# A change to a kernel

A Trainium2 kernel in raw Bass. Each change is traced through the code before it is run; then its result is given, and at the end why.

## The inputs

From the reference program:

~~~python
D_MODEL = 1024
BATCH = 1
SEQ = 512
DEPTH = 2
CHUNK = 64
Q_BLOCK = 128
PLE_DIM = 256
MIX_WIDTH = D_MODEL // 2
POOL_WINDOWS = (2, 4, 8, 16)
POOL_GROUPS = len(POOL_WINDOWS)
POOL_GROUP_DIM = MIX_WIDTH // POOL_GROUPS
CONV_WIDTH = 3
ATTN_HEADS = 4
ATTN_HEAD_DIM = MIX_WIDTH // (2 * ATTN_HEADS)
ATTN_V_DIM = 2 * ATTN_HEAD_DIM
ATTN_QK_WIDTH = ATTN_HEADS * 2 * ATTN_HEAD_DIM
ATTN_V_WIDTH = ATTN_HEADS * ATTN_V_DIM
N_BRANCHES = 3
D_IN = 4 * MIX_WIDTH + 2 * ATTN_QK_WIDTH + ATTN_V_WIDTH + N_BRANCHES * D_MODEL
D_FF = 4 * D_MODEL
EPS = 1e-6
NEG_INF = -1e30
DEPTH_2 = 1
ROPE_THETA = 500000.0
NEG = -1e30
MLA_HEADS = 8
MLA_NOPE = 64
MLA_ROPE = 32
MLA_QK = MLA_NOPE + MLA_ROPE
MLA_V = 64
MLA_Q_LORA = 768
MLA_KV_LORA = 256
NSA_HEADS = 8
NSA_KV_GROUPS = 2
NSA_REP = NSA_HEADS // NSA_KV_GROUPS
NSA_HEAD = 64
NSA_ROT = NSA_HEAD // 4
CMP_LEN = 32
CMP_STRIDE = 16
CMP_HIDDEN = 256
SEL_LEN = 64
SEL_TOP = 8
SEL_Q_BLOCK = 64
WINDOW = 256
N_NSA_BRANCH = 3
N_BRANCH = 2
def setup_inputs(seed=0):
    out = dict(first_inputs(seed))
    for name, value in second_inputs(seed + 1).items():
        if name != "x":
            out[name + "_2"] = value
    return out
def setup_inputs(seed=0):
    import zlib
    import numpy as np
    out = dict(_drawn_inputs(seed))
    spreads = {}
    factors = {'lam_q1': 6.374,
     'lam_q2': 4.282,
     'norm_ple_g': 3.674,
     'ada_b_2': 7.103,
     'norm1_gain_2': 8.0,
     'mla_q_a_gain_2': 8.0,
     'mla_w_q_b_2': 7.754,
     'mla_kv_a_gain_2': 22.473,
     'mla_q_gain_2': 8.0,
     'mla_k_gain_2': 8.0,
     'nsa_q_gain_2': 8.0,
     'nsa_kc_gain_2': 8.0,
     'nsa_ks_gain_2': 35.486,
     'nsa_kw_gain_2': 30.709,
     'cmp_pos_k_2': 8.0,
     'cmp_w1_k_2': 8.0,
     'cmp_w2_k_2': 8.0,
     'cmp_pos_v_2': 8.0,
     'cmp_w1_v_2': 4.433,
     'cmp_w2_v_2': 3.607,
     'norm2_gain_2': 8.0}
    for name, (base, spread) in spreads.items():
        noise = np.random.default_rng([zlib.crc32(name.encode()), seed]).standard_normal(out[name].shape)
        drawn = base * np.exp(spread * noise) if base else spread * noise
        out[name] = __import__('jax').numpy.asarray(drawn.astype(out[name].dtype))
    for name, factor in factors.items():
        out[name] = (out[name] * factor).astype(out[name].dtype)
    return out
~~~

## The kernel

This version passes the check below. Parts that the changes do not touch are left out, as marked.

~~~python
import math
from contextlib import ExitStack
import numpy as np
import concourse.bass as bass
from concourse import mybir
P = 128
S = 512
D = 1024
KT = D // P
DEPTH = 2
QB = S // P
UNIT = 2048
# ... lines 13 to 21 left out
def stages():
    out = []
    for l in range(DEPTH):
        out += [(f"qk{l}", 4, 2), (f"v{l}", 2, 2), (f"gate_b{l}", 4, 2), (f"conv_in{l}", 6, 2),
                (f"pool_in{l}", 2, 2), (f"out_b{l}", 2, 4), (f"gate_a{l}", 4, 2), (f"out_a{l}", 2, 4),
                (f"gate_c{l}", 4, 2), (f"out_c{l}", 2, 4), (f"w_o{l}", 4, 2), (f"mlp{l}", 32, 2),
# ... lines 28 to 34 stand in the diff
ALONG = {0: ("gate_b0", 0), 1: ("gate_b1", 0), DEPTH: ("gate_mla1", 2), DEPTH + 1: ("gate_nsa1", 2)}
def bank_table():
# ... lines 37 to 43 stand in the diff
    return banks, turns
def stream_table():
    table, n, g = {}, 0, 0
    for name, units, tiles in stages():
        table[name] = (n, g, units, tiles)
        n, g = n + units, g + units * tiles
# ... lines 50 to 56 left out
def vec_table():
    w = []
    for l in range(DEPTH):
# ... lines 60 to 69 left out
def program(nc, weights, ada, c_row_d, vecs_d, consts_d, x_t, p_t, pool_w, cmp_w1, cmp_w2, positions, out):
    F32, F32R, I32 = mybir.dt.float32, mybir.dt.float32r, mybir.dt.int32
    ALU, ACT, AX = mybir.AluOpType, mybir.ActivationFunctionType, mybir.AxisListType
    ST, NU = stream_table()
    BANK, TURN = bank_table()
    VT, NV = vec_table()
    CT, NCOL = const_table()
    ctx = ExitStack()
    with ctx:
# ... lines 79 to 89 left out
            gate = place.enter_context(nc.sbuf_tensor("gate", [P, KT, S], F32))
            merged = place.enter_context(nc.sbuf_tensor("merged", [P, KT, S], F32))
        f_hi = sb("f_hi", [P, KT, S], F32R)
        f_lo = sb("f_lo", [P, KT, S], F32R)
        with ExitStack() as place:
            yq = place.enter_context(nc.sbuf_tensor("yq", [P, KT, S], F32))
        y_hi = sb("y_hi", [P, 4, S], F32R)
        y_lo = sb("y_lo", [P, 4, S], F32R)
# ... lines 98 to 121 left out
        psum = ctx.enter_context(nc.psum_tensor("ps", [P, 8, S], F32))
        ps = [psum[:, i, :] for i in range(8)]
# ... lines 124 to 138 left out
        def V(name, k=0, r=slice(0, P)):
            at, _ = VT[name]
# ... lines 141 to 152 left out
        class Counts:
# ... lines 154 to 163 left out
            def leave(self, turns):
                _, per, before = self.open.pop()
# ... lines 166 to 180 left out
        def evacuated(g, off4=0):
            return bank_free(g), TURN[g] + 1 + off4
        def bank(g):
            return ps[BANK[g]]
# ... lines 185 to 219 left out
        def nsa_steps():
# ... lines 221 to 231 left out
            for t in range(4):
                heads = (t, t + 4)
                for b in range(QB):
# ... lines 235 to 245 left out
                    out.append(dict(
# ... lines 247 to 251 left out
                        first=False, last=True, opens=False, closes=b == QB - 1, **base))
# ... lines 253 to 255 left out
        ATTENTION = [diff_steps()] * DEPTH + [mla_steps(), nsa_steps()]
        def applied(which, s):
            done = [x for a in ATTENTION[:which] for x in a] + ATTENTION[which][:max(0, s + 1)]
            return sum(x["kind"] != "cmp" for x in done)
        MC = [sum(len(x["sets"]) for a in ATTENTION[:i] for x in a) for i in range(len(ATTENTION) + 1)]
        def pieces(which):
# ... lines 262 to 272 stand in the diff
                return out
# ... lines 274 to 280 stand in the diff
        def probs(which, m):
            return pads[:, m % 4, 0:S]
        def score_bank(m):
            return ps[2 + m % 4]
        def both_scores(s):
            return psum[:, 2 + 2 * (s % 2):4 + 2 * (s % 2), :]
        def turned_to(s, j, diff):
            return pT[s % 2] if diff else (pT[0], pT[1], T[2], T[3])[2 * (s % 2) + j]
        def turns(which, s):
            return sum(1 if x["kind"] == "diff" else 2 for x in ATTENTION[which][:s])
        TURNS = [sum(turns(w, len(ATTENTION[w])) for w in range(i)) for i in range(len(ATTENTION) + 1)]
        def turn_bank(which, s, j):
            return ps[6] if which < DEPTH else ps[(6, 1)[(turns(which, s) + j) % 2]]
# ... lines 294 to 313 left out
        def _(sp):
# ... lines 315 to 324 left out
            def unit(n, off2=0):
                sp.wait_ge(sem("lo_made"), n - 1 + 2 * off2)
                src = weights[n] if isinstance(off2, int) else weights[n + 2 * off2]
                sp.dma_start(raw[n % 2][:, :], src).then_inc(*inc(loaded(n)))
# ... lines 329 to 344 left out
            for t in range(KT):
                sp.wait_ge(*evacuated(g_last + t))
                sp.dma_start(out[t], h[:, t, :]).then_inc(sem("stored"), 16)
            sp.wait_ge(sem("stored"), 16 * KT)
        @block.gpsimd
        def _(pool):
# ... lines 351 to 390 left out
        def _(act):
            c = Counts()
            def split(n, g, off2=0, off4=0):
                if n >= NU:
                    return
                act.wait_ge(*loaded(n, off2))
                if n >= 2:
                    act.wait_ge(*tile_done(g - 1, off4))
                act.activation(w_hi[n % 2][:, :], raw[n % 2][:, :], ACT.Copy).then_inc(sem("hi_made"), 1)
            def x_high(dst, src, **kw):
                act.wait_ge(*c.next("value_made"))
                act.activation(dst, src, kw.pop("func", ACT.Copy), **kw).then_inc(sem("xhi_made"), 1)
            def run(name, tile, per=None, loop=False, first=0, last=None):
                n0, g0, units, tpu = ST[name]
                last = units if last is None else last
                def body(u, off2, off4):
                    n, g = n0 + u, g0 + u * tpu
                    split(n + 1, g, off2, off4)
                    for j in range(tpu):
                        tile(u * tpu + j, g + j, off4, 4 * off4 if not isinstance(off4, int) else 0)
                if not loop:
                    for u in range(first, last):
                        body(u, 0, 0)
                    return
                with act.Fori(0, units // 2) as i:
                    c.enter(i, per or {})
                    for u in range(2):
                        body(u, i, i * (tpu // 2))
                    c.leave(units // 2)
# ... lines 420 to 431 left out
            def gained(dst, k, gain, *ready):
                if ready:
                    act.wait_ge(*ready)
                act.activation(dst[:, k, :], h[:, k, :], ACT.Copy, scale=gain).then_inc(sem("xhi_made"), 1)
            def norm_high(shift=None, dst=a_hi):
                for k in range(KT):
                    if shift is None:
                        x_high(dst[:, k, :], T[2 + k % 2][:, :])
                    else:
                        x_high(a_hi[:, k, :], T[2 + k % 2][:, :], func=ACT.Identity,
                               bias=mod[:, shift + k:shift + k + 1])
# ... lines 443 to 450 stand in the diff
                        exp(s, j, x)
                def exp(s, j, x):
                    m = 2 * s + j
# ... lines 454 to 463 left out
                def copy(s, j, x):
# ... lines 465 to 470 left out
                    else:
                        dst, src = turned_to(s, j, diff)[:, 0:x["w"]], bk[:, 0:x["w"]]
                    act.activation(dst, src, ACT.Copy).then_inc(sem("pT_made"), 1)
# ... lines 474 to 476 left out
                exps(1)
                if between:
                    between(1)
# ... lines 480 to 501 stand in the diff
                src = bank(g)[:, :] if isinstance(to, int) else bank(g)[:, :].unsqueeze(1)
                act.activation(dst, src, ACT.Tanh, scale=0.5).then_inc(bank_free(g), 1)
            def to_gate_times(t, g):
                act.wait_ge(*evacuated(g))
                act.activation(gate[:, t, :], gate[:, t, :], ACT.Tanh, scale=0.5).then_inc(sem("gated"), 1)
            def run_tokens(name, tile, first=None):
                n0, g0, units, _ = ST[name]
                for p in range(units // 2):
                    split(n0 + 2 * p + 1, g0 + 4 * p)
                    if p == 0 and first:
                        first()
                    if n0 + 2 * p + 2 < NU:
                        act.wait_ge(*loaded(n0 + 2 * p + 2))
                        act.wait_ge(*c.next("half_done"))
                        act.activation(w_hi[n0 % 2][:, :], raw[n0 % 2][:, :], ACT.Copy).then_inc(sem("hi_made"), 1)
                    for t in range(QB):
                        tile(4 * p + t, g0 + 4 * p + t)
            def nothing(t, g, off4, to):
# ... lines 520 to 531 left out
            for k in range(KT):
                act.wait_ge(sem(f"h_loaded{k - k % 2}"), 16)
                gained(a_hi, k, V("mix0", k))
                if k < 4:
                    at = slice(k * S, (k + 1) * S)
                    act.wait_ge(*quarter_loaded(k))
                    act.activation(w_hi[0][:, at], raw[0][:, at], ACT.Copy).then_inc(quarter_high(k)[0], 1)
# ... lines 539 to 544 left out
            for l in range(DEPTH):
# ... lines 546 to 552 left out
                def qk(i, g):
                    act.wait_ge(*tile_done(g))
                    act.activation(T[i % 2][:, :], bank(g)[:, :], ACT.Square).then_inc(sem("squares_made"), 1)
# ... lines 556 to 558 left out
                    if i == 0:
                        act.wait_ge(*c.next("norm_spread"))
                        act.activation(spread, ps[7][:, :], ACT.Copy).then_inc(sem("r_spread"), 1)
# ... lines 562 to 609 left out
                n0, g0, _, _ = ST[f"mlp{l}"]
                def up(ch):
                    for i in range(2):
                        load_ada(ada_index(l, False, ch, i))
                        for u in range(2):
                            split(n0 + u + 1, g0 + 2 * u, 4 * ch + i, 4 * ch + i)
                            if isinstance(ch, int) and ch == i == u == 0:
                                norm_std()
                                act.wait_ge(*c.next("norm_spread"))
                                act.activation(spread, ps[7][:, :], ACT.Copy).then_inc(sem("r_spread"), 1)
                            for j in range(2):
                                t = 2 * u + j
                                act.wait_ge(*evacuated(g0 + t, 4 * ch + i))
# ... lines 623 to 648 left out
                for t in range(2):
                    act.activation(y_hi[:, t, :], pads[:, 2 + t, 0:S], ACT.Copy).then_inc(sem("xhi_made"), 1)
# ... lines 651 to 653 left out
                def projected(t, g, off4, to):
# ... lines 655 to 657 left out
                    act.activation(proj[:, t, :], bank(g)[:, :], ACT.Copy).then_inc(bank_free(g), 1)
                run(f"ple_proj{l}", projected)
                act.wait_ge(*c.next("norm_spread"))
                act.activation(spread, ps[7][:, :], ACT.Copy).then_inc(sem("r_spread"), 1)
                def ple(t, g, off4, to):
                    act.wait_ge(*evacuated(g))
# ... lines 664 to 670 left out
            act.wait_ge(sem("ple_added"), 8 * DEPTH)
# ... lines 672 to 674 left out
            def lora_in(t, g, off4, to):
# ... lines 676 to 678 left out
                act.activation(T[t % 2][:, :], bank(g)[:, :], ACT.Square).then_inc(sem("squares_made"), 1)
# ... lines 680 to 686 left out
            def misc(t, g, off4, to):
                act.wait_ge(*tile_done(g))
                act.activation(pads[0:56, 2, 0:S], bank(g)[0:56, :], ACT.Copy).then_inc(bank_free(g), 1)
# ... lines 690 to 706 left out
            def next_high(n):
                act.wait_ge(*loaded(n))
                act.wait_ge(*c.next("half_done"))
                act.activation(w_hi[n % 2][:, :], raw[n % 2][:, :], ACT.Copy).then_inc(sem("hi_made"), 1)
            n, g, _, _ = ST["mla_kv"]
# ... lines 712 to 725 left out
            n, g, _, _ = ST["mla_q0"]
# ... lines 727 to 731 left out
            n, g, _, _ = ST["gate_mla0"]
            g = ST["mla_q2"][1]
            for t in range(QB):
                act.wait_ge(*tile_done(g + t))
                if t >= 1:
                    act.wait_ge(*evacuated(g + t - 1))
# ... lines 738 to 744 left out
            n, g, _, _ = ST["gate_mla0"]
# ... lines 746 to 756 left out
            def turned(i):
                act.wait_ge(*c.next("turned"))
                at, bk = slice(i % 4 * P, i % 4 * P + P), by_four(ps[6 + i % 2][:, :])
                if i < 4:
                    act.activation(qt[:, :, at], bk, ACT.Copy, scale=scaled[:, 5:6]).then_inc(sem("qk_made"), 1)
                else:
                    act.activation(kt[:, 0, at], bk[:, 0, :], ACT.Copy, scale=V("nsa_ks"))
                    act.activation(kt[:, 1, at], bk[:, 1, :], ACT.Copy, scale=V("nsa_kw")).then_inc(sem("qk_made"), 1)
# ... lines 765 to 780 left out
            def compressed():
# ... lines 782 to 785 left out
                act.activation(kt[r, 2, 256:384], ps[5][r, 0:P], ACT.Copy).then_inc(sem("vc_made"), 1)
                act.wait_ge(sem("kc_summed"), 1)
                act.activation(std(0)[r, 0:2], ss(0)[r, 0:2], ACT.Sqrt, scale=1.0 / 64, bias=C("eps", r))\
                    .then_inc(sem("kc_std"), 1)
            run_tokens("nsa_kv", lambda t, g: nsa_block(4 + t, g), first=compressed)
            turned(6)
            turned(7)
# ... lines 793 to 799 stand in the diff
                    split(n2 + 1, g2)
                to_gate(i, g2 + i, 0, 0)
            attention(DEPTH + 1, nsa_gates)
            run("out_nsa", merged_high)
            run("w_out", lambda t, g, off4, to: square(t, *evacuated(g)))
            norm_std()
            norm_high(shift=24)
            for ch, tiles in enumerate(CHUNKS_2):
                def up(t, g, off4, to):
                    if t % 2 == 0:
                        act.wait_ge(*tile_done(g, off4))
                        act.activation(T[0][:, :], bank(g)[:, :], ACT.Tanh, scale=0.5)\
                            .then_inc(sem("ff_tanh"), 1)
                    else:
                        u = t // 2
                        x_high(f_hi[:, u, :] if isinstance(to, int) else f_hi[:, bass.ds(u + 2 * off4, 1), :],
# ... lines 816 to 819 left out
        def _(dve):
            c = Counts()
            def seq(ins, tile=None):
                if tile is not None:
                    dve.wait_ge(*evacuated(tile))
# ... lines 825 to 827 left out
            def split(n, off2=0):
                if n >= NU:
                    return
                dve.wait_ge(sem("hi_made"), n + 1 + 2 * off2)
                dve.tensor_tensor(w_lo[n % 2][:, :], raw[n % 2][:, :], w_hi[n % 2][:, :].bitcast(F32), ALU.subtract).then_inc(sem("lo_made"), 1)
            def x_low(dst, src, hi, tile=None):
                dve.wait_ge(*c.next("xhi_made"))
                ins = dve.tensor_tensor(dst, src, hi.bitcast(F32), ALU.subtract)
                if tile is None:
                    x_done(ins)
                else:
                    ins.then_inc(bank_free(tile[0]), 1)
                    dve.wait_ge(*evacuated(*tile))
# ... lines 841 to 843 left out
            def run(name, tile, per=None, loop=False):
                n0, g0, units, tpu = ST[name]
                def body(u, off2, off4):
                    n, g = n0 + u, g0 + u * tpu
                    split(n + 1, off2)
                    for j in range(tpu):
                        tile(u * tpu + j, g + j, off4, 4 * off4 if not isinstance(off4, int) else 0)
                if not loop:
                    for u in range(units):
                        body(u, 0, 0)
                    return
                with dve.Fori(0, units // 2) as i:
                    c.enter(i, per or {})
                    for u in range(2):
                        body(u, i, i * (tpu // 2))
                    c.leave(units // 2)
            def run_tokens(name, tile, first=None):
                n0, g0, units, _ = ST[name]
# ... lines 862 to 929 left out
            def gate_times(t, g):
                dve.wait_ge(*tile_done(g))
                dve.tensor_tensor(gate[:, t, :], bank(g)[:, :], spread, ALU.mult).then_inc(bank_free(g), 1)
            def gated(n):
                return lambda: dve.wait_ge(sem("gated"), 8 * n)
            def attention(which, between=None):
                steps = ATTENTION[which]
                layer = which
                diff = steps[0]["kind"] == "diff"
# ... lines 939 to 964 left out
                def weigh(s):
# ... lines 966 to 995 left out
                    for j in range(2):
                        p = probs(which, 2 * s + j)[:, 0:w]
                        weighed = c.next("att_made")
                        if "gate" in x:
                            ins = dve.tensor_scalar(p, p, small[:, 12 + j:13 + j], x["gate"][j], ALU.mult, ALU.mult)
                        else:
# ... lines 1002 to 1008 stand in the diff
                    maxes(1)
                    between()
                else:
# ... lines 1012 to 1017 stand in the diff
                        maxes(s + 2)
                    if s >= 2 and steps[s - 2]["closes"]:
                        t = steps[s - 2]["tile"]
                        dve.wait_ge(sem("pv_done"), applied(which, s - 2))
                        if diff:
                            r = over(stat[:, 48 + 4 * (t % 2):52 + 4 * (t % 2)], P)
# ... lines 1024 to 1035 stand in the diff
                def tile(t, g, off4, to):
                    dve.wait_ge(*tile_done(g))
                    if t == 0:
                        gates_ready()
                    dst = merged[:, t, :] if first else T[t % 2][:, :]
                    dve.scalar_tensor_tensor(dst, gate[:, t, :], 1.0, bank(g)[:, :], ALU.add, ALU.mult)\
                        .then_inc(bank_free(g), 1)
                    if first:
                        return
                    dve.wait_ge(*evacuated(g))
                    if not last:
                        seq(dve.tensor_tensor(merged[:, t, :], merged[:, t, :], dst, ALU.add))
                        return
                    u = T[2 + t % 2][:, :]
                    dve.tensor_tensor(u, merged[:, t, :], dst, ALU.add).then_inc(sem("value_made"), 1)
                    dve.wait_ge(*c.next("xhi_made"))
                    x_done(dve.scalar_tensor_tensor(a_lo[:, t, :], u, 0.5, a_hi[:, t, :].bitcast(F32),
                                                    ALU.mult, ALU.subtract))
                return tile
# ... lines 1055 to 1075 left out
            def modulation(l):
# ... lines 1077 to 1079 left out
                for name, at_scale, to in (("n1", 8, 8), ("n2", 32, 16)):
                    last = dve.scalar_tensor_tensor(scaled[:, to:to + 8], mod[:, at_scale:at_scale + 8], 1.0,
                                                    V_range(name), ALU.add, ALU.mult)
                last.then_inc(sem("mod_made"), 1)
# ... lines 1084 to 1095 left out
            def rope_tables():
                dve.wait_ge(sem("tables_made"), 1)
                def build(cos, sin, blocks, at, half, name):
                    n = blocks.stop - blocks.start
                    c_in, s_in = (trig[:, i, blocks, at:at + half] for i in range(2))
                    g1, g2 = (copies(V_range(name)[:, half * i:half * i + half], n) for i in range(2))
# ... lines 1102 to 1105 left out
                every = slice(0, QB)
# ... lines 1107 to 1122 left out
            for k in range(KT):
                gained_low(a_lo, a_hi, k, V("mix0", k))
                if k < 4:
                    cols = slice(k * S, (k + 1) * S)
# ... lines 1127 to 1129 left out
            for l in range(DEPTH):
                for j in range(2):
                    last = dve.tensor_tensor(small[:, 2 * l + j:2 * l + j + 1], V(f"lam{l}", 2 * j),
                                             V(f"lam{l}", 2 * j + 1), ALU.mult)
            last.then_inc(sem("lam_terms"), 1)
# ... lines 1135 to 1147 left out
            for l in range(DEPTH):
# ... lines 1149 to 1167 left out
                def conv(t, g, off4, to):
# ... lines 1169 to 1174 left out
                    dve.wait_ge(*evacuated(g - 1))
                    dve.tensor_tensor(pads[:, 0, PAD:ROW], T[1][:, :], bank(g)[:, :], ALU.mult)\
                        .then_inc(bank_free(g), 1)
                    dve.wait_ge(*evacuated(g))
# ... lines 1179 to 1189 left out
                def pool_in(t, g, off4, to):
                    dve.wait_ge(*tile_done(g))
                    dve.tensor_tensor(pads[:, 0, PAD:ROW], bank(g)[:, :], spread, ALU.mult).then_inc(bank_free(g), 1)
                    dve.wait_ge(*evacuated(g))
# ... lines 1194 to 1246 left out
                n0, g0, _, _ = ST[f"mlp{l}"]
                def up(ch):
                    for i in range(2):
                        for u in range(2):
# ... lines 1251 to 1257 left out
                            for j in range(2):
                                t = 2 * u + j
                                dve.wait_ge(*tile_done(g0 + t, 4 * ch + i))
                                dve.scalar_tensor_tensor(T[t % 2][:, :], bank(g0 + t)[:, :], 0.0, spread,
                                                         ALU.max, ALU.mult).then_inc(bank_free(g0 + t), 1)
# ... lines 1263 to 1274 left out
                def down(ch, i, squares=False):
                    for u in range(2):
# ... lines 1277 to 1279 left out
                        for j in range(2):
                            t = 2 * u + j
                            dve.wait_ge(*tile_done(g0 + 8 + t, 4 * ch + i))
                            dst = h[:, bass.ds(t + 4 * i, 1), :]
                            dve.tensor_tensor(dst, dst, bank(g0 + 8 + t)[:, :].unsqueeze(1), ALU.add)\
                                .then_inc(bank_free(g0 + 8 + t), 1)
# ... lines 1286 to 1320 left out
                def ple(t, g, off4, to):
                    dve.wait_ge(*tile_done(g))
                    dve.tensor_tensor(T[t % 2][:, :], bank(g)[:, :], spread, ALU.mult).then_inc(bank_free(g), 1)
# ... lines 1324 to 1375 left out
            n, g, _, _ = ST["mla_kv"]
# ... lines 1377 to 1407 left out
            def nsa_c(t, g, off4, to):
# ... lines 1409 to 1411 left out
                for grp in range(2):
                    r = slice(64 * grp, 64 * grp + 64)
                    for par in range(2):
                        dst = flat[64 * par:64 * par + 64].rearrange("p (l g n) -> p l g n", l=16, g=2)[:, :, grp, 0:CMP_N]
                        for lh in range(2):
# ... lines 1417 to 1421 left out
                            last = dve.tensor_tensor(dst[:, 8 * lh:8 * lh + 8, :], src, pos, ALU.add)
                last.then_inc(bank_free(g), 1)
# ... lines 1424 to 1460 left out
                dve.tensor_scalar(kt[:, 3, 0:256], ps[5][:, 0:256], 0.5, None, ALU.mult).then_inc(sem("hT_made"), 1)
                compressed_keys()
            dve.wait_ge(sem("hid_tanh"), 1)
            dve.scalar_tensor_tensor(pT[0][:, 256:512], pT[0][:, 0:256], 1.0, ps[4][:, 0:256], ALU.add, ALU.mult)\
# ... lines 1465 to 1471 stand in the diff
            run("out_nsa", add_merged(False, True))
            run("w_out", with_squares(add_h_times(16)))
            norm(lambda k: scaled[:, 16 + k:17 + k], shift=24)
            for ch, tiles in enumerate(CHUNKS_2):
                def up(t, g, off4, to):
                    if t % 2 == 0:
                        dve.wait_ge(*c.next("ff_tanh"))
                        dve.scalar_tensor_tensor(T[1][:, :], T[0][:, :], 1.0, bank(g)[:, :], ALU.add, ALU.mult)\
                            .then_inc(bank_free(g), 1)
                        dve.wait_ge(*evacuated(g, off4))
                    else:
                        u = t // 2
                        dve.wait_ge(*tile_done(g, off4))
                        dve.scalar_tensor_tensor(T[2][:, :], T[1][:, :], 0.5, bank(g)[:, :], ALU.mult, ALU.mult)\
# ... lines 1486 to 1495 left out
        def _(pe):
# ... lines 1497 to 1509 left out
            def weight(n, lo, hi):
                return w_hi[n % 2][:, lo:hi], w_lo[n % 2][:, lo:hi]
            def ready(n, off2=0):
                pe.wait_ge(sem("lo_made"), n + 1 + 2 * off2)
            def unit(n, g, x, kts, cols, off2=0, off4=0, m=P, tiles=None, k0=0, inputs=None, before=None, between=None):
                ready(n, off2)
                count = cols // P if tiles is None else tiles
                if inputs is not None and count <= 2:
                    for j in range(count):
                        if TURN[g + j] > 0 or not isinstance(off4, int):
                            pe.wait_ge(bank_free(g + j), TURN[g + j] + off4)
                    for k in range(kts):
                        pe.wait_ge(*inputs[k])
                        for j in range(count):
                            a = weight(n, k * cols + j * P, k * cols + j * P + m)
                            for p, q in ((0, 0), (0, 1), (1, 0)):
                                ins = pe.matmul(bank(g + j)[0:m, :], a[p], x[q][:, k0 + k, :],
                                                start=k == 0 and (p, q) == (0, 0),
                                                stop=k == kts - 1 and (p, q) == (1, 0))
                            if k == kts - 1:
                                ins.then_inc(sem("tile_done"), 1)
                        if between:
                            between(k)
                    return
                for j in range(count):
                    if before:
                        before(j)
                    pairs = [(weight(n, k * cols + j * P, k * cols + j * P + m),
                              (x[0][:, k0 + k, :], x[1][:, k0 + k, :])) for k in range(kts)]
                    products(bank(g + j)[0:m, :], n, g + j, off4, pairs, inputs if j == 0 else None)
            def run_tokens(name, x, inputs=None, after=None, halfway=None, between=None, first=None):
                n0, g0, units, _ = ST[name]
# ... lines 1542 to 1573 left out
            A, Fx, Y = (a_hi, a_lo), (f_hi, f_lo), (y_hi, y_lo)
            def run(name, x, kts, cols, loop=False, after=None, tiles=None, inputs=None, before=None):
                n0, g0, units, tpu = ST[name]
                if not loop:
                    for u in range(units):
                        unit(n0 + u, g0 + u * tpu, x, kts, cols, tiles=tiles, before=before,
                             inputs=inputs if u == 0 else None)
                        if after:
                            after(u)
                    return
                with pe.Fori(0, units // 2) as i:
                    for u in range(2):
                        unit(n0 + u, g0 + u * tpu, x, kts, cols, i, i * (tpu // 2),
                             inputs=inputs if u == 0 else None)
# ... lines 1588 to 1614 left out
            def attention(which, between=None):
                steps, m0 = ATTENTION[which], MC[which]
                diff = steps[0]["kind"] == "diff"
# ... lines 1618 to 1633 left out
                def turn(s, j):
# ... lines 1635 to 1642 left out
                    if which >= DEPTH and i == 1:
                        pe.wait_ge(*evacuated(ST["gate_mla0" if which == DEPTH else "gate_nsa0"][1] + 1))
# ... lines 1645 to 1653 left out
                def apply(s):
# ... lines 1655 to 1658 left out
                    if x["opens"] and any(y["closes"] for y in steps[:s]):
                        pe.wait_ge(*c.next("o_made" if diff else "x_made"))
# ... lines 1661 to 1665 left out
                    for i in range(n):
                        for j in range(len(x["values"])):
                            v, p = x["values"][j][i], turned_to(s, j, diff)[:, i * P:(i + 1) * P]
                            a, b = (p, v) if diff else (v, p)
                            ins = pe.matmul(x["out"][j], a, b, start=x["first"] and i == 0 and "cmp" not in x,
# ... lines 1671 to 1688 stand in the diff
                    between(0)
                scores(1)
                if between:
                    between(1)
                for s in range(len(steps)):
                    for j in range(1 if diff else 2):
                        turn(s, j)
                    if s + 2 < len(steps):
                        scores(s + 2)
                    for at in plan[s]:
                        piece(*at)
                    if s >= 1:
                        apply(s - 1)
                apply(len(steps) - 1)
# ... lines 1703 to 1707 left out
            def first_unit(inputs):
                n, g, _, _ = ST["qk0"]
# ... lines 1710 to 1720 left out
            for l in range(DEPTH):
                x_tiles = coming(8)
                g = ST[f"qk{l}"][1]
                def turn(i):
                    pe.wait_ge(*evacuated(g + i))
# ... lines 1726 to 1734 left out
                pe.wait_ge(*evacuated(ST[f"v{l}"][1] + 3))
# ... lines 1736 to 1773 left out
                n0, g0, _, _ = ST[f"mlp{l}"]
# ... lines 1775 to 1780 left out
                def down(ch, i):
                    hidden = [(sem("hidden"), 32 * l + k + 1 + 8 * ch) for k in range(KT)]
# ... lines 1783 to 1810 left out
            n, g, _, _ = ST["misc"]
            unit(n, g, A, 8, 56, m=56, tiles=1)
            def lora_sums(u):
                if u == 0:
                    pe.wait_ge(sem("lora_added"), 1)
                    token_sums(ps[4][:, 0:QB], pads[:, 0, 0:S]).then_inc(sem("kv_summed"), 1)
                    pe.wait_ge(*evacuated(ST["misc"][1]))
# ... lines 1818 to 1833 left out
            n, g, _, _ = ST["mla_kv"]
# ... lines 1835 to 1849 left out
            for u in range(3):
                ready(n + u)
                for i, t in enumerate((3, 2, 0, 1) if u == 0 else range(QB)):
                    if u == 0:
                        for tile in {3: (), 2: (7,), 0: (4, 5), 1: (6,)}[t]:
                            pe.wait_ge(*evacuated(g + tile))
# ... lines 1856 to 1867 left out
            def gate_half(name, j, half):
                n, g, _, _ = ST[name]
# ... lines 1870 to 1884 left out
            for t in (0, 1):
                pe.wait_ge(*evacuated(ST["mla_q2"][1] + t))
# ... lines 1887 to 1890 left out
            for t in (2, 3):
                pe.wait_ge(*evacuated(ST["mla_q2"][1] + t))
# ... lines 1893 to 1902 left out
            def compress():
                pe.wait_ge(sem("cmp_loaded"), 64)
                pe.wait_ge(*evacuated(ST["nsa_c"][1] + 1))
# ... lines 1906 to 1927 left out
            def turn_keys(j):
# ... lines 1929 to 1932 left out
                    pe.transpose(ps[4][:, 0:CMP_W], pT[1][0:CMP_W, 256:384], C("ident", slice(0, CMP_W), 0, CMP_W))\
                        .then_inc(sem("kc_turned"), 1)
            pe.wait_ge(sem("small_loaded"), 16 * (DEPTH + 1))
            compress()
# ... lines 1937 to 1945 stand in the diff
                    gate_half("gate_nsa0", 1, 0)
            ready(ST["gate_nsa0"][0])
            gate_half("gate_nsa0", 0, 0)
            for _ in range(2):
                at = c.next("qk_made")
# ... lines 1951 to 1961 stand in the diff
            x_tiles = coming(8)
            for ch, tiles in enumerate(CHUNKS_2):
                run(f"ffn_up{ch}", A, 8, 256, loop=True, inputs=x_tiles if ch == 0 else None)
                hidden = [evacuated(ST[f"ffn_up{ch}"][1] + 2 * k + 1) for k in range(tiles)]
                run(f"ffn_down{ch}", Fx, tiles, 256, inputs=hidden)
def feature_units(w, kts, cols):
    K, N = w.shape
    assert K == kts * P and N % cols == 0
    u = w.reshape(kts, P, N // cols, cols).transpose(2, 1, 0, 3).reshape(N // cols, P, kts * cols)
# ... lines 1971 to 1980 left out
def lay_out(a):
    f = lambda name: np.asarray(a[name])
    zero = lambda *s: np.zeros(s, np.float32)
    units = []
# ... lines 1985 to 2004 left out
    c_q, c_kv, k_pe, q_n, k_c, v_c, k_s, v_s, k_w, v_w, g_n, g_mla, g_nsa = cut
# ... lines 2006 to 2011 left out
    units += [lora[0:1], feature_units(misc, 8, 56), lora[1:4],
# ... lines 2013 to 2016 left out
            for n in ("cmp_w1_k_2", "cmp_w1_v_2")]
    nsa_kv = halves(np.concatenate([k_s, k_w, v_s, v_w], 1))
    units += [feature_units(np.concatenate([k_c, v_c], 1), 8, 256), halves(q_pairs)]
# ... lines 2020 to 2026 stand in the diff
        n = P * tiles
        pair = np.stack([f(m)[0][:, at:at + n].reshape(D, tiles, P) for m in ("ffn_w_gate_2", "ffn_w_up_2")], 2)
        units += [feature_units(pair.reshape(D, 2 * n), 8, 256),
                  feature_units(f("ffn_w_down_2")[0][at:at + n], tiles, 256)]
        at += n
    weights = np.concatenate(units, 0)
    ada = f("ada_w_2")[0].T.reshape(24, 2, P, D).transpose(0, 2, 1, 3).reshape(24, P, UNIT)
    c_row = np.tile(f("c_2").reshape(1, D), (P, 1))
    cols = {}
    tall = lambda v: v.reshape(-1, P).T
    twice = lambda v: np.concatenate([v, v])[:, None]
    for l in range(DEPTH):
        cols[f"mix{l}"] = tall(f("norm_mix_g")[l])
        cols[f"pool_scale{l}"] = tall(f("pool_scale")[l])
        cols[f"conv{l}"] = tall(f("conv_w")[l].reshape(-1))
# ... lines 2042 to 2049 left out
    every = lambda v: np.tile(v, (P, 1))
# ... lines 2051 to 2109 left out
~~~

## The check

Each version is built for the chip and then run in the instruction-level simulator with its race detector on. The run must end, and the outputs must be finite and agree with the reference within bounds. A version can fail by a data race, a semaphore race, a deadlock, NaN or inf, wrong values, a read of memory that it has not written, or a refusal by the build. The simulator fills memory that was never written with NaN and refuses most reads of bytes that still belong to an earlier tile.

## Change 1, to the kernel above

~~~diff
--- before.py
+++ after.py
@@ -28,7 +28,8 @@
                 (f"ple_proj{l}", 1, 8), (f"ple_gate{l}", 4, 2)]
     out += [("lora0", 1, 2), ("misc", 1, 1), ("lora1", 3, 2), ("mla_kv", 1, 8), ("mla_q0", 1, 0),
             ("mla_q1", 1, 0), ("mla_q2", 1, 4), ("gate_mla0", 1, 2), ("gate_mla1", 3, 2), ("nsa_c", 1, 2), ("nsa_q", 2, 2),
-            ("nsa_kv", 2, 2), ("out_mla", 2, 4), ("gate_nsa0", 1, 2), ("gate_nsa1", 3, 2), ("out_nsa", 2, 4), ("w_out", 4, 2)]
+            ("nsa_kv", 2, 2), ("out_mla0", 1, 4), ("gate_nsa0", 1, 2), ("out_mla1", 1, 4),
+            ("gate_nsa1", 3, 2), ("out_nsa", 2, 4), ("w_out", 4, 2)]
     for c, tiles in enumerate(CHUNKS_2):
         out += [(f"ffn_up{c}", tiles, 2), (f"ffn_down{c}", 4, 2)]
     return out
@@ -37,7 +38,7 @@
     banks, turns, seen = [], [], [0] * 4
     for name, units, tiles in stages():
         for i in range(units * tiles):
-            b = i % {"gate_b0": 2, "gate_b1": 2, "gate_mla1": 1, "gate_nsa1": 1}.get(name, 4)
+            b = i % {"gate_b0": 2, "gate_b1": 2, "gate_mla1": 1, "gate_nsa1": 1, "out_mla1": 1}.get(name, 4)
             banks.append(b)
             turns.append(seen[b])
             seen[b] += 1
@@ -262,11 +263,15 @@
             n = len(ATTENTION[which])
             if which not in ALONG:
                 return [[] for _ in range(n)]
-            _, _, units, tiles = ST[ALONG[which][0]]
+            name, first_gate = ALONG[which]
+            n0, g0, units, tiles = ST[name]
             out = [[] for _ in range(n)]
+            every = [[(n0 + i // tiles, g0 + i, i % tiles, k, KT, first_gate + i) for k in range(KT)]
+                     for i in range(units * tiles)]
             if which > DEPTH:
-                share = [0] + [2, 2, 1, 1, 2, 1, 1, 1, 1] * 3 + [2, 2, 2, 2, 1, 1, 1, 1]
-                every = [(i // tiles, i % tiles, k) for i in range(units * tiles) for k in range(KT)]
+                n1, g1, _, _ = ST["out_mla1"]
+                every = [(n1, g1 + j, j, k, 4, None) for j in range(4) for k in range(4)] + sum(every, [])
+                share = [0, 2, 2, 2, 2, 0, 2, 2, 2, 2] + [3, 2, 2, 1, 3, 2, 1, 1, 2] * 2 + [3, 2, 2, 2, 2, 1, 1, 1]
                 assert len(share) == n and sum(share) == len(every)
                 for s in range(n):
                     out[s], every = every[:share[s]], every[share[s]:]
@@ -274,7 +279,7 @@
             for i in range(units * tiles):
                 first, last = (n * i // (units * tiles), n * (i + 1) // (units * tiles))
                 for k in range(KT):
-                    out[first + (last - first) * k // KT].append((i // tiles, i % tiles, k))
+                    out[first + (last - first) * k // KT].append(every[i][k])
             return out
         def by_block(x):
             return x.rearrange("p (b n) -> p b n", n=CMP_W)
@@ -443,8 +448,8 @@
             def attention(which, between=None):
                 steps = ATTENTION[which]
                 diff = steps[0]["kind"] == "diff"
-                along, plan = ALONG.get(which), pieces(which)
-                n0, g0, _, tpu = ST[along[0]] if along else (0, 0, 0, 0)
+                plan = pieces(which)
+                y = f_hi if which > DEPTH else y_hi
                 def exps(s):
                     x = steps[s]
                     for j in range(2):
@@ -480,22 +485,22 @@
                 for s in range(len(steps) + 2):
                     if s >= 2 and steps[s - 2]["closes"] and not diff:
                         act.wait_ge(sem("pv_done"), applied(which, s - 2))
-                        act.activation(y_hi[:, steps[s - 2]["tile"], :], ps[7][:, :], ACT.Copy)\
+                        act.activation(y[:, steps[s - 2]["tile"], :], ps[7][:, :], ACT.Copy)\
                             .then_inc(sem("xhi_made"), 1)
                     if s < len(steps):
                         for j in range(1 if diff else 2):
                             copy(s, j, steps[s])
                         if s + 2 < len(steps):
                             exps(s + 2)
-                        for u, j, k in plan[s]:
+                        for n, g, j, k, kts, t in plan[s]:
                             if j == k == 0:
-                                split(n0 + u + 1, g0 + u * tpu)
-                            if k == KT - 1 and not diff:
-                                to_gate(along[1] + tpu * u + j, g0 + tpu * u + j, 0, 0)
+                                split(n + 1, g)
+                            if k == kts - 1 and not diff and t is not None:
+                                to_gate(t, g, 0, 0)
                     if diff and 1 <= s <= len(steps):
-                        for u, j, k in plan[s - 1]:
-                            if k == KT - 1:
-                                to_gate_times(tpu * u + j, g0 + tpu * u + j)
+                        for n, g, j, k, kts, t in plan[s - 1]:
+                            if k == kts - 1:
+                                to_gate_times(t, g)
             def to_gate(t, g, off4, to):
                 act.wait_ge(*tile_done(g, off4))
                 dst = gate[:, t, :] if isinstance(to, int) else gate[:, bass.ds(t + to, 1), :]
@@ -793,7 +798,7 @@
             act.wait_ge(sem("kc_turned"), 1)
             act.activation(kt[:, 2, P:P + CMP_W], ps[4][:, 0:CMP_W], ACT.Copy, scale=V("nsa_kc"))\
                 .then_inc(sem("kc_made"), 1)
-            run("out_mla", nothing)
+            run("out_mla0", nothing)
             n2, g2, _, _ = ST["gate_nsa0"]
             def nsa_gates(i):
                 if i == 0:
@@ -1002,7 +1007,7 @@
                             ins = dve.tensor_scalar(p, p, small[:, 12 + j:13 + j], None, ALU.mult)
                         ins.then_inc(sem("att_made"), 1)
                 plan = pieces(which)
-                n0, g0, _, tpu = ST[ALONG[which][0]] if which in ALONG else (0, 0, 0, 0)
+                y = (f_lo, f_hi) if which > DEPTH else (y_lo, y_hi)
                 maxes(0)
                 if between:
                     weigh(0)
@@ -1012,6 +1017,9 @@
                     maxes(1)
                     weigh(0)
                 for s in range(len(steps) + 2):
+                    for n, g, j, k, kts, t in plan[s - 1] if 1 <= s <= len(steps) else ():
+                        if k == kts - 1 and t is None:
+                            add_merged(True, False)(4 + j, g, 0, 0)
                     if s + 1 < len(steps):
                         weigh(s + 1)
                     if s + 2 < len(steps):
@@ -1024,12 +1032,12 @@
                             dve.tensor_tensor(by_four(qt[:, t, :]), by_four(ps[7][:, :]), r, ALU.mult)\
                                 .then_inc(sem("o_made"), 1)
                         else:
-                            x_low(y_lo[:, t, :], ps[7][:, :], y_hi[:, t, :])
-                    for u, j, k in plan[s - 1] if 1 <= s <= len(steps) else ():
+                            x_low(y[0][:, t, :], ps[7][:, :], y[1][:, t, :])
+                    for n, g, j, k, kts, t in plan[s - 1] if 1 <= s <= len(steps) else ():
                         if j == k == 0:
-                            split(n0 + u + 1)
-                        if k == KT - 1 and diff:
-                            gate_times(tpu * u + j, g0 + tpu * u + j)
+                            split(n + 1)
+                        if k == kts - 1 and diff:
+                            gate_times(t, g)
             def nothing(t, g, off4, to):
                 pass
             def add_merged(first, last):
@@ -1465,7 +1473,7 @@
                 .then_inc(sem("hid_made"), 1)
             run_tokens("nsa_kv", lambda t, g: nsa_block(4 + t, g), first=compressed)
             gates_ready = lambda: dve.wait_ge(*evacuated(ST["gate_mla1"][1] + 5))
-            run("out_mla", add_merged(True, False))
+            run("out_mla0", add_merged(True, False))
             attention(DEPTH + 1, lambda: split(ST["gate_nsa0"][0] + 1))
             g_nsa = ST["gate_nsa1"][1]
             gates_ready = lambda: dve.wait_ge(*evacuated(g_nsa + 5))
@@ -1671,18 +1679,17 @@
                                             stop=x["last"] and i == n - 1)
                     ins.then_inc(sem("pv_done"), 1)
                 plan = pieces(which)
-                n0, g0, _, tpu = ST[ALONG[which][0]] if which in ALONG else (0, 0, 0, 0)
-                def piece(u, j, k):
-                    n, g = n0 + u, g0 + tpu * u + j
+                def piece(n, g, j, k, kts, t):
                     if j == k == 0:
                         ready(n)
                     if k == 0:
                         pe.wait_ge(bank_free(g), TURN[g])
-                    w = weight(n, k * 256 + j * P, k * 256 + (j + 1) * P)
+                    cols, x = (512, Y) if t is None else (256, A)
+                    w = weight(n, k * cols + j * P, k * cols + (j + 1) * P)
                     for p, q in ((0, 0), (0, 1), (1, 0)):
-                        ins = pe.matmul(bank(g)[:, :], w[p], A[q][:, k, :], start=k == 0 and (p, q) == (0, 0),
-                                        stop=k == KT - 1 and (p, q) == (1, 0))
-                    if k == KT - 1:
+                        ins = pe.matmul(bank(g)[:, :], w[p], x[q][:, k, :], start=k == 0 and (p, q) == (0, 0),
+                                        stop=k == kts - 1 and (p, q) == (1, 0))
+                    if k == kts - 1:
                         ins.then_inc(sem("tile_done"), 1)
                 scores(0)
                 if between:
@@ -1937,9 +1944,7 @@
             run_tokens("nsa_kv", A, after=lambda i: turn(3 + i) if i else None, halfway=lambda i: turn(2),
                        between={1: turn_hidden, 2: lambda: turn(3), 3: second_layers})
             inputs_ready(1)
-            n, g, _, tpu = ST["out_mla"]
-            unit(n, g, Y, 4, 512, before=turn_keys)
-            unit(n + 1, g + tpu, Y, 4, 512)
+            unit(*ST["out_mla0"][0:2], Y, 4, 512, before=turn_keys)
             def gates_between(i):
                 gate_half("gate_nsa0", i, 1)
                 if i == 0:
@@ -1951,11 +1956,11 @@
             pe.wait_ge(*at)
             pe.wait_ge(sem("kc_made"), 1)
             pe.wait_ge(sem("vc_made"), 1)
-            for t in (6, 7):
-                pe.wait_ge(*evacuated(ST["out_mla"][1] + t))
+            for t in (2, 3):
+                pe.wait_ge(*evacuated(ST["out_mla0"][1] + t))
             attention(DEPTH + 1, gates_between)
             inputs_ready(1)
-            run("out_nsa", Y, 4, 512)
+            run("out_nsa", Fx, 4, 512)
             x_tiles = coming(8)
             run("w_out", A, 8, 256, inputs=x_tiles)
             norm()
@@ -2020,7 +2025,7 @@
     g_nsa = feature_units(g_nsa, 8, 256)
     o_mla = out_units(f("w_o_mla_2")[0])
     cmp1 = np.concatenate(cmp1, 0)
-    units += [nsa_kv, o_mla, g_nsa]
+    units += [nsa_kv, o_mla[0:1], g_nsa[0:1], o_mla[1:2], g_nsa[1:4]]
     units += [out_units(o_nsa), feature_units(f("w_out_2")[0], 8, 256)]
     at = 0
     for tiles in CHUNKS_2:
~~~

### Trace

1. The diff, hunk by hunk.
- `stages()`: `out_mla` becomes `out_mla0` and `out_mla1`, with `gate_nsa0` between them.
- `bank_table`: `out_mla1` is put on bank 0.
- `pieces`: tuples become `(n, g, j, k, kts, t)`; for `which > DEPTH`, 16 output-projection pieces precede 48 gate pieces, with a new `share`.
- ACT `attention`: `y = f_hi` in the NSA attention; splits follow the tuple; `to_gate` runs only for `t is not None`.
- ACT main line: `run("out_mla0", nothing)`.
- DVE `attention`: `y = (f_lo, f_hi)`; `add_merged(True, False)(4 + j, ...)` runs along the steps; `split(n + 1)`.
- DVE main line: `out_mla0` only.
- PE `piece`: 512 columns with `Y`, or 256 with `A`.
- PE main line: one `out_mla0` unit; waits on its tiles 2 and 3; `out_nsa` reads `Fx`.
- `lay_out`: units reordered.

2. Does the weight order match the stage order? Stages run nsa_kv, out_mla0 (1), gate_nsa0 (1), out_mla1 (1), gate_nsa1 (3), out_nsa. The layout gives `nsa_kv, o_mla[0:1], g_nsa[0:1], o_mla[1:2], g_nsa[1:4]`, then `out_units(o_nsa)`. They match.

3. Does `share` add up? The first ten entries sum to 16. `[3,2,2,1,3,2,1,1,2]` sums to 17, twice 34, over 18 entries. The last eight sum to 14. That is 36 entries and 64 pieces, against 16 + 6*8 = 64. The old list had 1 + 27 + 8 = 36 entries, so both asserts hold.

4. Banks. Scores use `ps[2 + m % 4]`, banks 2 to 5; turns use 6 and 1; `pv` uses 7. Bank 0 is left for out_mla1 and gate_nsa1. out_mla0 used banks 0 to 3, and PE waits on `evacuated` of tiles 2 and 3 before the later scores. Bank 1 is covered by `pe.wait_ge(*evacuated(... "gate_nsa0"][1] + 1))` in `turn`. This closes.

5. Can the new pieces deadlock? Steps 1 and 2 hold two pieces each, so out tile 0 is complete at PE step 2. At step 3 PE waits `bank_free(g)` for tile 1. DVE provides it at the top of its loop s=3, from `plan[2]`, after loop s=2 did `weigh(3)` and `maxes(4)`. `scores(4)` was issued by PE in its step 2 before that step's pieces, and `weigh(3)` rests on `scores(3)`, issued in step 1. No printed wait points forward. A middle tile behaves the same: tile 2 ends at step 7, is drained at DVE s=8, and PE needs it at step 8. The last gate tile ends at step 35 and ACT drains it. This closes on the printed lines.

6. Splits. ACT's `nsa_gates` splits `n2 + 1`, now out_mla1, after `tile_done(g2 - 1)`, the last out_mla0 tile. The first out piece then splits gate_nsa1's first unit after `tile_done(g - 1)`, gate_nsa0's last tile, so that weight slot is free. DVE splits out_mla1 through `lambda: split(ST["gate_nsa0"][0] + 1)` and the next one through `split(n + 1)`. The units line up.

7. `gate` lifetime for the moved half. DVE reads MLA gates 4 to 7 in the pieces. ACT overwrites `gate[:, 4]` only after `tile_done` of a later bank-0 tile. PE starts that tile after waiting `bank_free` for out_mla1's tiles, which DVE increments with the `scalar_tensor_tensor` that reads the gate. The order closes. `add_merged(True, False)` with t = 4..7 skips `gates_ready`, which the t = 0 call in out_mla0 has already met.

8. Who else owns the bytes of `f_hi` and `f_lo`? The allocation is

`gate = place.enter_context(nc.sbuf_tensor("gate", [P, KT, S], F32))`, `merged = ...` of the same shape, both inside a `place` scope; then at the outer indentation `f_hi = sb("f_hi", [P, KT, S], F32R)` and `f_lo`.

The scope has closed when `f_hi` is allocated, so its space is freed and handed out again. Each of the four takes 8*512*4 = 16384 bytes per partition; 32 KiB of gate and merged match 32 KiB of f_hi and f_lo. The next scope does the same: `yq` is 16384 bytes, followed by `y_hi` and `y_lo` of 8192 each. The start of the first scope is in left-out lines, so another tensor ahead of `gate` cannot be excluded; with none, `f_hi` is `gate` and `f_lo` is `merged`.

9. Did the old code live with that overlap? The printed FFN use of `f_hi` follows `w_out`, by which time `merged` has been turned into `a_hi`/`a_lo`. There gate and merged are dead, so sharing was safe. During NSA attention both are live: `merged` holds the MLA branch, and `gate` receives the NSA gates.

10. The attention by hand. There are 36 steps for four head tiles, nine each if evenly divided, so tile 0 closes about step 8. At about s=10 ACT writes `f_hi[:, 0, :]` over `gate[:, 0, :]`, which `to_gate` filled with NSA gate 0. DVE's `x_low(y[0][:, t, :], ...)` then writes `f_lo[:, 0, :]` over `merged[:, 0, :]`, which `add_merged` filled in out_mla0. Tiles 1 and 2 follow likewise. Gate tile 2 completes at piece 24, step 13, and tile 3 at piece 32, step 18; `f_hi` tiles 2 and 3 come near s=28 and s=37, after those gates. So `gate[:, 0:4]` ends as attention output and `merged[:, 0:4]` as its small low part.

11. What is read afterwards? In `out_nsa` DVE computes `(gate[:, t, :] + 1.0) * bank(g)`, then `tensor_tensor(u, merged[:, t, :], dst, ALU.add)`. For t = 0..3 the gate is a y value and the MLA contribution is lost. All the data stay finite, and half of the merged rows are wrong before `w_out`.

12. Would a race be reported first? The gate bytes were written by ACT and are overwritten by ACT; the merged bytes are written and overwritten by DVE, with semaphore waits between. The old MLA gate 0..3 reads by DVE are long finished through the out_mla0 evacuation waits. In `out_nsa` PE reads `f_hi`/`f_lo` while DVE reads `gate`/`merged`; reads do not conflict, and the last add writes `T` and `a_lo`, not `merged`. `x_low` waits `xhi_made` before reading `f_hi`. No unordered pair appears.

13. Could the read be of unwritten memory? All these bytes have been written in full, and both names are raw tensors of 4-byte elements. NaN fill plays no part.

14. Weighing: order, banks, splits and counts hold. The decisive matter is the reuse of `f_hi`/`f_lo` while `gate` and `merged` live in the same space, met on every schedule. The forecast is finite but wrong outputs, with a small doubt over the left-out start of the scope.

Verdict before the run: it gives wrong values (chance of passing: 12 in 100).

### Result

The version read memory that it had not written, or went out of bounds.

~~~text
RuntimeError: Attempt to read data for sbuf tensor gate (id: 16) accessed memory that's potentially conflicting with
  - f_hi (line 81, 
~~~

## Trying a fix

Step 8 found this overlap, and steps 9 to 11 its effect. The message, cut after the `f_hi` entry, names a read of `gate` (id 16) against the later owner `f_hi` (line 81). The repair must store NSA output outside `gate` and `merged`; `y_hi` and `y_lo` become free once `out_mla1` finishes.

~~~diff
--- before.py
+++ after.py
@@ -450,5 +450,4 @@
                 diff = steps[0]["kind"] == "diff"
                 plan = pieces(which)
-                y = f_hi if which > DEPTH else y_hi
                 def exps(s):
                     x = steps[s]
@@ -486,5 +485,5 @@
                     if s >= 2 and steps[s - 2]["closes"] and not diff:
                         act.wait_ge(sem("pv_done"), applied(which, s - 2))
-                        act.activation(y[:, steps[s - 2]["tile"], :], ps[7][:, :], ACT.Copy)\
+                        act.activation(y_hi[:, steps[s - 2]["tile"], :], ps[7][:, :], ACT.Copy)\
                             .then_inc(sem("xhi_made"), 1)
                     if s < len(steps):
@@ -1008,5 +1007,4 @@
                         ins.then_inc(sem("att_made"), 1)
                 plan = pieces(which)
-                y = (f_lo, f_hi) if which > DEPTH else (y_lo, y_hi)
                 maxes(0)
                 if between:
@@ -1033,5 +1031,5 @@
                                 .then_inc(sem("o_made"), 1)
                         else:
-                            x_low(y[0][:, t, :], ps[7][:, :], y[1][:, t, :])
+                            x_low(y_lo[:, t, :], ps[7][:, :], y_hi[:, t, :])
                     for n, g, j, k, kts, t in plan[s - 1] if 1 <= s <= len(steps) else ():
                         if j == k == 0:
@@ -1961,5 +1959,5 @@
             attention(DEPTH + 1, gates_between)
             inputs_ready(1)
-            run("out_nsa", Fx, 4, 512)
+            run("out_nsa", Y, 4, 512)
             x_tiles = coming(8)
             run("w_out", A, 8, 256, inputs=x_tiles)
~~~

All 16 `out_mla1` pieces lie in steps 0 to 9. Tile 0 likely closes at step 8, and PE issues `apply(8)` after step 9's pieces. ACT and DVE wait for its `pv_done` before overwriting `y_hi` and `y_lo`, so the last reads are over, and `gate` and `merged` stay intact. The left-out step list could close a tile earlier, which would make a race; the average of nine steps per tile speaks against that. A pass is likely. Chance of passing: 85 in 100.

The patched version passed the check.

The run confirms that moving the attention output back to `y_hi` and `y_lo` removes the refused read; the patched version was not run on a chip. The patch cures the fault and keeps the split of `out_mla` and its pieces along the steps. It gives up only the separate output buffer. At which step tile 0 closes rests on left-out lines. No hunk was tested alone, so `f_lo` over `merged` is not proven.

## Why change 1 failed

The rule that decides the case comes from the check above: the simulator refuses most reads of bytes that still belong to another tile. Before the change, the printed FFN writes to `f_hi` came after `out_nsa`, when the last read of the gates was over.

On a chip, if the two ranges coincide as is likely, the attention output would overwrite gate values that `out_nsa` multiplies, giving wrong numbers (not run).

The trace in hindsight. Steps 8 to 11 found the overlap. Step 13 is what went wrong. It said "All these bytes have been written in full, and both names are raw tensors of 4-byte elements", and weighed only the NaN fill. The stated check also "refuses most reads of bytes that still belong to an earlier tile". Holding that rule against step 11's read of `gate[:, t, :]` after the write to `f_hi` would have given a refused read, which stops the run before any comparison of values. Step 14 and the verdict carry the same mistake: they forecast finite but wrong outputs.

Step 10's mapping of `f_hi[:, 0, :]` to `gate[:, 0, :]` rests on equal starts, which the message does not show.

Step 9's account of the old kernel stands. Step 3's sums recount correctly: 16, 34 and 14 make 64 over 36 entries.

To carry over. When a change moves a result into a buffer allocated after a closed scope, list the tensors of that scope and find their last reads; a read of the shared bytes under the old name, after a write under the new one with no write under the old name in between, is in most cases refused by this simulator before values are compared.
